# A change to a kernel

A Trainium2 kernel in raw Bass. Each change is traced through the code before it is run; then its result is given, and at the end why.

## The inputs

From the reference program:

~~~python
D_MODEL = 1024
BATCH = 1
SEQ = 512
DEPTH = 1
DEC_BATCH = 8
DEC_SEQ = 16
PAST_LEN = 512
CHUNK = 64
D_CONV = 1024
CONV_W = 3
N_RET_HEADS = 4
RET_DK = 256
RET_DV = 512
D_RET_QK = N_RET_HEADS * RET_DK
D_RET_V = N_RET_HEADS * RET_DV
D_FF = 2816
ROPE_BASE = 10000.0
LN_EPS = 1e-5
GN_EPS = 1e-6
ALPHA = (2 * DEPTH) ** 0.25
BETA = (8 * DEPTH) ** -0.25
SPLITS = (D_CONV, D_CONV, D_CONV, D_RET_QK, D_RET_QK, D_RET_V, D_RET_V, D_MODEL, D_MODEL)
D_IN = sum(SPLITS)
kernel_name = "hybrid_shortconv_retention_macaron_deepnorm_step"
_drawn_inputs = setup_inputs
def setup_inputs(seed: int = 0) -> dict:
    key = jax.random.key(seed)
    ks = jax.random.split(key, 24)
    f32 = jnp.float32
    def nrm(k, shape, scale):
        return jax.random.normal(k, shape, f32) * scale
    def gain(k):
        return 1.0 + nrm(k, (DEPTH, D_MODEL), 0.02)
    def bias(k):
        return nrm(k, (DEPTH, D_MODEL), 0.02)
    col_scale = jnp.concatenate([
        jnp.full((n,), BETA if i in (2, 5) else 1.0, f32) for i, n in enumerate(SPLITS)])
    return {
        "x_prompt": nrm(ks[0], (BATCH, SEQ, D_MODEL), 1.0),
        "x_sample": nrm(ks[1], (DEC_BATCH, DEC_SEQ, D_MODEL), 1.0),
        "cache_conv": nrm(ks[2], (DEPTH, DEC_BATCH, CONV_W - 1, D_CONV), 1.0),
        "state_ret": nrm(ks[3], (DEPTH, DEC_BATCH, N_RET_HEADS, RET_DK, RET_DV), 1.0),
        "ln1_g": gain(ks[4]),
        "ln1_b": bias(ks[5]),
        "ffn1_w_up": nrm(ks[6], (DEPTH, D_MODEL, 2 * D_FF), D_MODEL ** -0.5),
        "ffn1_w_down": nrm(ks[7], (DEPTH, D_FF, D_MODEL), BETA * D_FF ** -0.5),
        "w_in": nrm(ks[8], (DEPTH, D_MODEL, D_IN), D_MODEL ** -0.5) * col_scale,
        "conv_w": nrm(ks[9], (DEPTH, CONV_W, D_CONV), CONV_W ** -0.5),
        "w_conv_br": nrm(ks[10], (DEPTH, D_CONV, D_MODEL), BETA * D_CONV ** -0.5),
        "w_ret_br": nrm(ks[11], (DEPTH, D_RET_V, D_MODEL), BETA * D_RET_V ** -0.5),
        "w_out": nrm(ks[12], (DEPTH, D_MODEL, D_MODEL), BETA * D_MODEL ** -0.5),
        "ln2_g": gain(ks[13]),
        "ln2_b": bias(ks[14]),
        "ffn2_w_up": nrm(ks[15], (DEPTH, D_MODEL, 2 * D_FF), D_MODEL ** -0.5),
        "ffn2_w_down": nrm(ks[16], (DEPTH, D_FF, D_MODEL), BETA * D_FF ** -0.5),
        "ln3_g": gain(ks[17]),
        "ln3_b": bias(ks[18]),
    }
def setup_inputs(seed=0):
    import zlib
    import numpy as np
    out = dict(_drawn_inputs(seed))
    spreads = {}
    factors = {'ln2_g': 2.717, 'ln2_b': 2.836, 'ln3_g': 2.875, 'ln3_b': 2.903}
    for name, (base, spread) in spreads.items():
        noise = np.random.default_rng([zlib.crc32(name.encode()), seed]).standard_normal(out[name].shape)
        drawn = base * np.exp(spread * noise) if base else spread * noise
        out[name] = __import__('jax').numpy.asarray(drawn.astype(out[name].dtype))
    for name, factor in factors.items():
        out[name] = (out[name] * factor).astype(out[name].dtype)
    return out
~~~

## The kernel

This version passes the check below. Parts that the changes do not touch are left out, as marked.

~~~python
from contextlib import ExitStack
import concourse.bass as bass
import numpy as np
from concourse import mybir
D = 1024
NP, NS_, TS = 512, 8, 16
NT = NP + NS_ * TS
TT = NT // 128
PT = NP // 128
HALF = NT // 2
KT = D // 128
D_FF = 2816
FT = D_FF // 128
PAIRS = 10
GROUPS = (2, 4, 4, 4, 4, 4)
# ... lines 16 to 20 left out
EARLY = 3
FIRST_UNITS = 3
FIRST_HI = 4
# ... lines 24 to 30 stand in the diff
FFN_CHUNKS = 4 + FT
QUADS = 2 * PAIRS
NQRAW = 2
# ... lines 34 to 52 stand in the diff
QUAD_COUNT = (QUADS, len(PROJECTIONS), QUADS)
QUAD_START = (0, QUADS, QUADS + len(PROJECTIONS))
QUAD_GROUP = (4, len(PROJECTIONS), 4)
PROJ = QUAD_START[1]
PROJ_BANKS = 2 * 4 + 3 * QUADS + 2 * TT * len(GROUPS) + 2 * TT + 2 * 4
HEADS_BANKS = PROJ_BANKS + 3 * len(PROJECTIONS) + 1 + 2 * 2 + 2 * KT
def stage_of(n):
    return sum(n >= at for at in QUAD_START[1:])
# ... lines 61 to 70 left out
def swishes(q):
    return sum(is_swish(p) for p in range(q))
# ... lines 73 to 76 left out
def spills(q, parity):
    return sum(is_spilled(p) for p in range(parity, q, 2))
def gates_made(q):
    return 4 + sum(is_gate(p) for p in range(q + 1))
# ... lines 81 to 83 left out
    def __init__(self, at=0):
        self.at = at
# ... lines 86 to 89 left out
    def add(self, k=1):
        self.at += k
# ... lines 92 to 128 left out
def chained(n, product):
    stage = stage_of(n)
    return 4 * QUAD_START[stage] + LINK[stage][local(n), product] + 1
def operand(n, what):
    stage = stage_of(n)
# ... lines 134 to 142 left out
def build_layer(nc, a):
# ... lines 144 to 146 left out
    with ctx:
        def sb(name, shape, dt=f32):
            return ctx.enter_context(nc.sbuf_tensor(name, shape, dt))
        def sem(name):
            return ctx.enter_context(nc.semaphore(name))
        z = sb("z", [128, TT, D])
        xh_at = (nc.sbuf_base + 31) // 32 * 32
        xh = sb("xh", [128, KT, NT], f32r)
        xl_at = (nc.sbuf_base + 31) // 32 * 32
        xl = sb("xl", [128, KT, NT], f32r)
        assert xl_at == xh_at + 4 * KT * NT
        raw_at = (nc.sbuf_base + 31) // 32 * 32
        raw = sb("raw", [128, NSPL, D])
        wl = nc.alloc_sbuf_tensor_at("wl", [128, NSPL, D], f32r, offset=raw_at)
        wh = sb("wh", [128, NSPL, D], f32r)
# ... lines 162 to 174 left out
        class Region:
            def __init__(self, at=slab):
                self.at = at
            def take(self, name, shape, dt=f32):
                at = self.at
                self.at += -(-4 * int(np.prod(shape[1:])) // 32) * 32
                assert self.at <= end, (name, self.at, end)
                return nc.alloc_sbuf_tensor_at(name, shape, dt, offset=at)
            def level_with(self, other_at):
                self.at += (other_at - self.at) % LEVEL
# ... lines 185 to 217 left out
        om = Region(og_at)
        ogh, ogl = om.take("ogh", [128, 4, NT], f32r), om.take("ogl", [128, 4, NT], f32r)
        qx = hm.take("qx", [128, 2, 144])
        gate_r = Region(xh_at).take("gate_r", [128, KT, NT])
        mix = Region(xl_at).take("mix", [128, KT, NT])
# ... lines 223 to 225 left out
        kd, on5 = Region(hm.at).take("kd", [128, TT, DK]), hm.take("on5", [128, DV])
# ... lines 227 to 232 left out
        ogt = Region(hm.at).take("ogt", [128, 1280])
        sc = hm.take("sc", [128, 1424])
        rot = Region(rot_at).take("rot", [128, 2, NT])
        on = Region(hm.at).take("on", [128, 5, DV])
        qkr = Region(hm.at)
# ... lines 238 to 240 left out
        rope = Region(hm.at).take("rope", [128, 2, NT])
        sk = Region(og_at)
        k4 = [sk.take(n, [128, DK], f32r) for n in ("k4h", "k4l")]
        sv = Region(hm.at + 2 * 4 * NT)
        v4 = [sv.take(n, [128, DV], f32r) for n in ("v4h", "v4l")]
        sg = hm.take("sg", [128, 4, NT])
        z_kept = Region(sums_at).take("z_kept", [128, TT, D])
        y = Region(sums_at).take("y", [128, TT, D])
        squares = t32[:, :, 0:D]
        cm = Region(sums_at)
# ... lines 251 to 262 stand in the diff
            return wh[:, s, :] if s < NSPL else wh_x[s - NSPL][:, :]
# ... lines 264 to 276 stand in the diff
        quad_hi, quad_ready = sem("quad_hi"), sem("quad_ready")
        chain_full, chain_copied = sem("chain_full"), sem("chain_copied")
        y_full = sem("y_full")
        c22_made, quad_summed = sem("c22_made"), sem("quad_summed")
        sig_made, h_summed, h_hi = sem("sig_made"), sem("h_summed"), sem("h_hi")
        t_summed, t_hi, t_ready = sem("t_summed"), sem("t_hi"), sem("t_ready")
        chunk_used = sem("chunk_used")
# ... lines 284 to 302 left out
        z_ready = sem("z_ready")
# ... lines 304 to 317 left out
        def cols(k, w, of):
            return of[:, k * w:(k + 1) * w]
# ... lines 320 to 337 left out
        def pair(b):
            return ps[:, b:b + 2, 0:HALF]
# ... lines 340 to 343 left out
        def gated_parts(n):
            dp, pt = (n // 2, n % 2) if n < 4 else (n - 4, None)
            dvs = slice(2 * dp, 2 * dp + 2)
            if n < 4:
                def part(t):
                    return t[:, dvs, 256 * pt:256 * pt + 256].rearrange("p k (t r) -> p t k r", t=2)
                tmp = ogt[:, 512 * pt:512 * pt + 512].rearrange("p (t k r) -> p t k r", t=2, k=2)
                return part(ogh), part(ogl), tmp, part(sg)
            at = 1024 if n == 4 else 0
            return (ogh[:, dvs, NP:NT], ogl[:, dvs, NP:NT],
                    ogt[:, at:at + 256].rearrange("p (k r) -> p k r", k=2), sg[:, dvs, NP:NT])
        U_V, U_K, U_SC, U_O0, U_OP, U_G, U_T = 0, 5, 10, 14, 15, 19, 21
# ... lines 356 to 366 stand in the diff
            def load(n):
# ... lines 368 to 387 stand in the diff
                if n == QUAD_START[stage] + QUAD_COUNT[stage] + (NQRAW if stage == 0 else 0):
                    return
                for part, what in ((0, S3), (1, A22)):
                    slot = 2 * (n % NQRAW) + part
                    if n >= NQRAW:
                        sync.wait_ge(quad_ready, operand(n - NQRAW, what))
                    sync.dma_start(qraw[:, slot, :], a["quads"][2 * n + part]).then_inc(quad_loaded[slot], 16)
                qk.add()
            def load_x(n):
                half, ks = X_PIECES[n]
                c, f = slice(half * HALF, (half + 1) * HALF), slice(ks[0], ks[-1] + 1)
                sync.dma_start(xin[:, f, c], a["x_T"][:, f, c]).then_inc(x_in[n], 16)
            def ffn(k):
                if k == 0:
                    load_x(0)
                load(1)
# ... lines 404 to 407 left out
                load(2)
                if k == 1:
                    sync.wait_ge(merged_ready, KT)
                    for slot in range(4):
                        sync.wait_ge(state_out[slot], 32 * H)
                load_quad(2 * k)
                load_quad(2 * k)
                load(3)
                for g in range(1, len(GROUPS)):
                    load(2)
                    load_quad(2 * k)
                    load(1)
                    for _ in range(3):
                        load_quad(2 * k)
                    load(1)
            def spill(q):
                if not is_spilled(q):
                    return
                what, j = PROJECTIONS[q]
                if is_gate(q):
                    sync.wait_ge(gate_made, gates_made(q))
                    at = 2 * int(what[2])
                    dst = a["gate_c" if what[1] == "c" else "gate_r"][:, at:at + 2, :]
                elif is_swish(q):
# ... lines 432 to 434 left out
                           a["swish"][h0:h1 + 1, :, m0, :].rearrange("h p c -> p h c"))
                else:
                    sync.wait_ge(psum_free, PROJ_BANKS + 3 * (q + 1))
# ... lines 438 to 448 stand in the diff
                sync.dma_start(a["gate_c"][:, 0:2, :], yr[:, 0:2, :]).then_inc(gates_saved, 16)
                sync.dma_start(a["gate_r"][:, 0:2, :], yr[:, 2:4, :]).then_inc(gates_saved, 16)
# ... lines 451 to 453 left out
                load(2)
# ... lines 455 to 462 left out
                load(KT - 3)
            def head_loads(i):
                load(HEAD_CHUNKS - 2)
# ... lines 466 to 473 left out
            for i in range(H - 1):
                head_loads(i)
                load(2)
# ... lines 477 to 480 left out
            for n in range(KT // 2):
                ms = slice(2 * n, 2 * n + 2)
                sync.dma_start(gate_r[:, ms, :], a["gate_r"][:, ms, :]).then_inc(gate_r_in[n], 16)
                sync.dma_start(mix[:, ms, :], a["mix"][:, ms, :]).then_inc(mix_in[n], 16)
                if n in (0, 2):
                    load(1)
            load(KT)
# ... lines 488 to 490 left out
            for half in range(2):
                sync.wait_ge(y_done, 2 + half)
                sync.dma_start(cols(half, 512, y_rows(TT - 1)), cols(half, 512, y[:, TT - 1, :])).then_inc(y_out, 16)
            assert (ck.at, qk.at) == (CHUNKS, sum(QUAD_COUNT))
        @block.gpsimd
        def _(pool):
            ck, hk, qk = Count(FIRST_HI), Count(FIRST_HI), Count()
            def high(n):
# ... lines 499 to 540 stand in the diff
                if n == QUAD_START[stage] + QUAD_COUNT[stage]:
                    return
                c0, c1 = 2 * (n % NQRAW), 2 * (n % NQRAW) + 1
# ... lines 544 to 550 left out
                    pool.wait_ge(quad_ready, operand(n - 1, S3))
                pool.tensor_tensor(qs[:, 2, :], qraw[:, c0, 0:512], qraw[:, c0, 512:1024],
                                   ALU.add).then_inc(pool_sums, 1)
# ... lines 554 to 570 stand in the diff
                    high(ck(3))
                    for part in range(3):
                        sums(2 * k)
                        if (g, part) == (len(GROUPS) - 1, 2):
                            pool.wait_ge(c22_made, QUAD_START[2 * k] + QUADS - 1)
                        low()
                    sums(2 * k)
# ... lines 578 to 588 stand in the diff
                    sums(1)
                    low()
                for _ in range(len(PROJECTIONS) - 5):
# ... lines 592 to 594 left out
            for _ in range(KT - 1 + H * HEAD_CHUNKS + KT - 1):
                high(ck(2))
                low()
            low()
# ... lines 599 to 604 left out
        def _(pe):
            ck, bk, hr, zr, hd, kc = (Count() for _ in range(6))
            owed = [False]
            def mm(out, lhs, rhs, start, stop, adds=False):
                ins = nc.tensor.matmul(out, lhs, rhs, start=start, stop=stop, skip_group_check=adds)
                if owed[0]:
                    owed[0] = False
                    ins.then_inc(chunk_used, 1)
# ... lines 613 to 623 left out
            def chunk():
                s = slot_of(ck.at)
                ck.add()
                if ck() > FIRST_HI:
                    pe.wait_ge(chunk_split, ck(-FIRST_HI))
                elif ck() > 1:
                    pe.wait_ge(first_low, ck(1))
                return s
            def idle_products(n, b):
                for _ in range(n):
                    mm(ps[:, b, 0:HALF], ones[:, 0:128], ones[:, :], True, True)
            def unit(w_of, x_hi, x_lo, kts, x_wait=None):
                b = bank(2)
                for half in range(2):
                    c = slice(half * HALF, (half + 1) * HALF)
                    for k in range(kts):
                        if x_wait:
                            x_wait(half, k)
                        last = mm3(ps[:, (b + half) % 8, 0:HALF], w_of(k), (x_hi[:, k, c], x_lo[:, k, c]),
                                   k == 0, k == kts - 1)
                    last.then_inc(psum_full, 1)
            def by_halves(own, w_ofs, x, kts, before_half, chunk_each=False, before_unit=None,
                          before_k=None):
                for half in range(2):
                    before_half(half)
                    c = slice(half * HALF, (half + 1) * HALF)
                    for u, w_of in enumerate(w_ofs):
                        if before_unit:
                            before_unit(half, u)
                        for k in range(kts):
                            if before_k:
                                before_k(half, u, k)
                            last = mm3(ps[:, (own + 2 * u) % 8 + half, 0:HALF], w_of(k),
                                       (x[0][:, k, c], x[1][:, k, c]), k == 0, k == kts - 1)
# ... lines 658 to 673 stand in the diff
                owed[0] = True
            def natural(n_chunks, l_hi, l_lo, before=None, led=None):
                b0 = bk.at - LEAD if led is not None else bk.at
                def product(s, k, t):
                    if k == 0:
                        bank()
                    tok, kk = slice(t * 128, (t + 1) * 128), k % 2
                    last = mm3(ps[:, (b0 + t) % 8, :], (l_hi[:, k, tok], l_lo[:, k, tok]),
                               (cols(kk, 512, w_hi(s)), cols(kk, 512, w_lo(s))),
# ... lines 683 to 685 left out
                for c in range(n_chunks):
                    leads = led is not None and c == 0
                    s = led if leads else chunk()
                    for kk in range(2):
                        if before and not leads:
                            before(2 * c + kk)
                        for t in range(LEAD if leads else 0, TT):
                            product(s, 2 * c + kk, t)
# ... lines 694 to 707 stand in the diff
                    for kk in range(2):
                        pe.wait_ge(merged_ready, 2 * c + kk + 1)
                        for t in range(TT):
                            product(s, 0, 2 * c + kk, t)
                    owed[0] = True
                pe.wait_ge(merged_ready, KT)
                parts = []
                for half, c in [(0, KT // 2 - 1)] + [(1, c) for c in range(KT // 2)]:
                    parts.append((chunk(), half, c))
# ... lines 717 to 723 stand in the diff
                    owed[0] = True
# ... lines 725 to 738 stand in the diff
                        product(led, 0, kk, t)
                owed[0] = by_tile
                parts = [] if by_tile else [(led, 0, 0)]
                for n, (half, k0) in enumerate(((1, 0), (0, 2), (1, 2))):
                    parts.append((chunk(), half, k0))
                    if n:
                        pe.wait_ge(h_ready, h0 + 4)
                    for t in range(EARLY):
                        for kk in range(2):
                            product(parts[-1][0], half, k0 + kk, t)
                if by_tile:
                    for t in range(EARLY, TT):
                        for s, half, k0 in parts:
# ... lines 752 to 758 stand in the diff
                        owed[0] = True
                bk.add(2 * TT - LEAD)
            def first_down():
                slots, b0 = [], bk.at
                def product(n, t, k):
                    tok = slice(t * 128, (t + 1) * 128)
                    last = mm3(ps[:, (b0 + n * TT + t) % 8, :], (hh[:, k, tok], hl[:, k, tok]),
                               (cols(k, 512, w_hi(slots[n])), cols(k, 512, w_lo(slots[n]))), k == 0, k == 1)
# ... lines 767 to 769 left out
                for k in range(2):
                    pe.wait_ge(h_ready, hr(k + 1))
                    for n, t in wide:
                        if k == 0:
                            if t == 0:
                                slots.append(chunk())
                            bank()
                        product(n, t, k)
                        if k == 1 and (n, t) == (0, TT - 1):
                            owed[0] = True
# ... lines 780 to 783 left out
                owed[0] = True
            def lead_down():
                pe.wait_ge(h_ready, hr(2))
                s = chunk()
                for t in range(LEAD):
                    b, tok = bank(), slice(t * 128, (t + 1) * 128)
                    for kk in range(2):
                        mm3(ps[:, b, :], (hh[:, kk, tok], hl[:, kk, tok]),
# ... lines 792 to 809 left out
            def quad(n):
# ... lines 811 to 814 left out
                if local(n) == 0:
                    pe.wait_ge(t_ready, 4 * stage_of(n) + 4)
# ... lines 817 to 827 left out
                elif stage_of(n) == 1:
                    unit_of_chunk()
# ... lines 830 to 838 left out
            def x_piece(half, k):
                for n, (h, ks) in enumerate(X_PIECES):
# ... lines 841 to 844 left out
            def ffn(first):
                if not first:
                    first_units()
                if first:
# ... lines 849 to 858 stand in the diff
                    if g:
                        for q in range(4):
                            led = quad(n)
# ... lines 862 to 865 left out
                    elif g < len(GROUPS) - 1:
# ... lines 867 to 869 left out
                    else:
                        last_down(led, h0, not first)
                    hr.add(tiles)
            def to_T(pieces):
                kept = zr.at // TT * 2 * TT
                for t, q in pieces:
                    b = bank()
                    if q == 0:
                        zr.add()
                        pe.wait_ge(z_ready, zr())
                    for k in range(4):
                        last = nc.tensor.transpose(cols(k, 128, ps[:, transposed_bank(b, t, q), :]),
                                                   cols(4 * q + k, 128, z[:, t, :]), ident[:, :])
                        if owed[0]:
                            owed[0] = False
                            last.then_inc(chunk_used, 1)
# ... lines 886 to 893 left out
            def first_units():
                own, kept = bk.at, (zr.at - EARLY) * 2
                slots = []
# ... lines 897 to 921 left out
            def transposed(srcs, done=True):
                b = bank()
                for k, src in enumerate(srcs):
                    last = nc.tensor.transpose(cols(k, 128, ps[:, b, :]), src, ident[:, :])
                    if owed[0]:
                        owed[0] = False
                        last.then_inc(chunk_used, 1)
# ... lines 929 to 956 left out
            def head(i):
# ... lines 958 to 986 left out
                for dp in range(2):
                    for t in range(0, PT, 2):
                        transposed([cols(2 * dp + k, 128, on[:, 1 + t + n, :]) for n in range(2) for k in range(2)])
                cross(1, i)
                assert bk.at - u0 == U_SP
                for d in range(2):
                    b = bank()
                    c = slice(d * 128, (d + 1) * 128)
# ... lines 995 to 998 left out
                assert bk.at - u0 == U_T5
                pe.wait_ge(psum_free, u0 + U_O1 + 1)
                for dp in range(2):
                    transposed([cols(2 * dp + k, 128, o) for k in range(2) for o in (on[:, 0, :], on5[:, :])])
                assert bk.at - u0 == U_S1A
                state_products(1, (0, 1))
                assert bk.at - u0 == U_OUT
                for m in range(4):
                    s = chunk()
                    w_ofs = [lambda k, u=u: (cols(2 * k + u, 128, w_hi(s)), cols(2 * k + u, 128, w_lo(s)))
# ... lines 1009 to 1012 left out
                    else:
                        for w_of in w_ofs:
                            unit(w_of, ogh, ogl, 4)
                    owed[0] = True
                    if m == 0:
                        state_products(1, (2, 3))
# ... lines 1019 to 1025 stand in the diff
                unit_of_chunk()
                unit_of_chunk(zh, zl, lambda half, k: pe.wait_ge(conv_ready, k + 1))
                for _ in range(KT - 1):
                    unit_of_chunk(zh, zl)
# ... lines 1030 to 1033 left out
            assert bk.at == HEADS_BANKS
# ... lines 1035 to 1039 left out
            assert ck.at == CHUNKS
        @block.scalar
        def _(act):
            bk, root, ad, sn, hi, kept = (Count() for _ in range(6))
# ... lines 1044 to 1054 left out
            def ln_load(k):
                act.dma_start(lng[:, :], a[f"ln{k}_g"].to_broadcast([128, D])).then_inc(ln_in, 16)
                act.dma_start(lnb[:, :], a[f"ln{k}_b"].to_broadcast([128, D])).then_inc(ln_in, 16)
# ... lines 1058 to 1068 left out
            def chain_copy(n, product, out, **kw):
                act.wait_ge(chain_full, chained(n, product))
                copy(out, ps[:, roles[n][0], 0:HALF], **kw).then_inc(chain_copied, 1)
# ... lines 1072 to 1076 left out
            def x_hi_parts(stage):
                for j, t in enumerate((0, 2, 1, 3)):
                    act.wait_ge(t_summed, 4 * stage + j + 1)
# ... lines 1080 to 1176 left out
            def to_T(pieces):
                copied = []
                for t, q in pieces:
                    b = transposed_bank(full(), t, q)
                    part = slice(4 * q, 4 * q + 4), slice(t * 128, (t + 1) * 128)
# ... lines 1182 to 1184 left out
                for part, x in copied:
                    kept.add()
                    act.wait_ge(x_low, kept())
                    copy(xin[:, part[0], part[1]], x).then_inc(x_kept, 1)
# ... lines 1189 to 1192 left out
            def first_hi_part(c, part=slice(0, D)):
                act.wait_ge(raw_loaded[c % NSPL], 16 * (c // NSPL + 1))
                copy(wh[:, c % NSPL, part], raw[:, c % NSPL, part]).then_inc(first_hi, 1)
# ... lines 1196 to 1205 left out
            act.wait_ge(chunk_split, FFN_CHUNKS - FIRST_HI)
# ... lines 1207 to 1254 left out
            def merge_hi(ms):
                for m in ms:
                    act.wait_ge(merged_sum, m + 1)
                    copy(xh[:, m, :], yr[:, m, :]).then_inc(merged_hi, 1)
# ... lines 1259 to 1273 left out
            def head(i):
# ... lines 1275 to 1311 left out
                def gated_hi(n):
                    act.wait_ge(psum_free, bk(1))
                    hi, _, tmp, _ = gated_parts(n)
# ... lines 1315 to 1352 left out
            act.wait_ge(z_ready, 2 * TT)
# ... lines 1354 to 1380 left out
        def _(dve):
# ... lines 1382 to 1398 left out
            def split(hi, lo, x):
                step(V.tensor_copy(hi, x))
                after()
                return tt(lo, x, hi.bitcast(f32), ALU.subtract)
            def quad_lo_part(n, what):
                lo.add()
                assert lo.at == operand(n, what)
                dve.wait_ge(quad_hi, lo())
                tt(quad_slot(wql, what), quad_source(n, what), quad_slot(wqh, what).bitcast(f32),
                   ALU.subtract).then_inc(quad_ready, 1)
# ... lines 1409 to 1418 left out
            def x_sums(stage):
                dve.wait_ge(psum_free, bk())
                b11, b12 = xin[:, 0:4, 0:HALF], xin[:, 0:4, HALF:NT]
                b21, b22 = xin[:, 4:8, 0:HALF], xin[:, 4:8, HALF:NT]
                n1, n2, t3, t4 = (four(t32[:, j, :]) for j in range(4))
# ... lines 1424 to 1429 stand in the diff
                dve.wait_ge(t_summed, t0 + 3)
                V.scalar_tensor_tensor(out=t4, in0=n2, scalar=-1.0, in1=b21, op0=ALU.mult,
                                       op1=ALU.subtract).then_inc(t_summed, 1)
            def x_lo_parts(stage, js=range(4)):
                dve.wait_ge(t_summed, 4 * stage + 4)
                for j, t in list(enumerate((0, 2, 1, 3)))[js[0]:js[-1] + 1]:
                    dve.wait_ge(t_hi, 4 * stage + j + 1)
                    tt(tl[:, t, :], t32[:, t, :], th[:, t, :].bitcast(f32), ALU.subtract).then_inc(t_ready, 1)
            def plain_tile(u):
# ... lines 1439 to 1448 left out
                tt(hl[:, u, :], h32[:, :], hh[:, u, :].bitcast(f32), ALU.subtract).then_inc(h_ready, 1)
            def h_lo_part(n):
# ... lines 1451 to 1454 left out
                tt(by_tile(hl[:, at:at + 2, :]), quad_tile(1), by_tile(h.bitcast(f32)),
                   ALU.subtract).then_inc(h_ready, 2)
# ... lines 1457 to 1470 left out
            def conv_sample(j):
                def seqs(v, m):
                    return tile(v, m)[:, NP:NT].rearrange("p (s r) -> p s r", s=NS_)
                parts = [(seqs(ccbuf, m), seqs(cy, m), cache[:, 2 * j + m, :, :], 2 * j + m) for m in range(2)]
# ... lines 1475 to 1511 left out
            def quad(n):
# ... lines 1513 to 1536 left out
                tt(c[:, 3, :], pu[:, n % 2, 2, :], ps[:, w, 0:HALF], ALU.subtract).then_inc(c22_made, 1)
# ... lines 1538 to 1546 left out
                tt(c[:, 0:2, :], pu[:, n % 2, 0:2, :], ps[:, y:y + 2, 0:HALF], ALU.add).then_inc(psum_free, banks_of(n))
# ... lines 1548 to 1578 left out
            def projections():
# ... lines 1580 to 1596 left out
                for k in range(KT):
                    dve.wait_ge(conv_hi, k + 1)
                    tt(zl[:, k, :], yr[:, k, :], zh[:, k, :].bitcast(f32), ALU.subtract).then_inc(conv_ready, 1)
# ... lines 1600 to 1683 left out
            def scale_and_shift(tiles):
                for t in tiles:
# ... lines 1686 to 1688 left out
                    V.scalar_tensor_tensor(out=z[:, t, :], in0=z[:, t, :], scalar=rt[:, 2, t:t + 1],
                                           in1=lnb[:, :], op0=ALU.mult, op1=ALU.add).then_inc(z_ready, 1)
# ... lines 1691 to 1773 left out
            def to_T(pieces):
                for t, q in pieces:
                    b = transposed_bank(full(), t, q)
                    act_result()
                    part = slice(4 * q, 4 * q + 4), slice(t * 128, (t + 1) * 128)
                    tt(xl[:, part[0], part[1]], ps[:, b, :].rearrange("p (a b) -> p a b", a=4),
                       xh[:, part[0], part[1]].bitcast(f32), ALU.subtract).then_inc(x_low, 1)
            def first_low_part(c, made, part=slice(0, D)):
                dve.wait_ge(first_hi, made)
                tt(wl[:, c % NSPL, part], raw[:, c % NSPL, part], wh[:, c % NSPL, part].bitcast(f32),
                   ALU.subtract).then_inc(first_low, 1)
            V.memset(ones[:, :].bitcast(f32), 1.0).then_inc(ones_made, 1)
            for n, (half, ks) in enumerate(X_PIECES):
                c, f = slice(half * HALF, (half + 1) * HALF), slice(ks[0], ks[-1] + 1)
                act_result()
                tt(xl[:, f, c], xin[:, f, c], xh[:, f, c].bitcast(f32), ALU.subtract).then_inc(x_ready, 1)
# ... lines 1790 to 1799 left out
            def normalise(b, c, out):
                V.tensor_scalar(out, ps[:, b, :], mv[:, c, 0:1], rt[:, 2, c:c + 1],
                                ALU.subtract, ALU.mult).then_inc(psum_free, 1)
# ... lines 1803 to 1815 left out
            def gated_lo(n):
                act_result()
                hi, lo, tmp, _ = gated_parts(n)
                step(tt(lo, tmp, hi.bitcast(f32), ALU.subtract))
            def head(i):
# ... lines 1821 to 1825 left out
                for t in range(TT):
                    b = full()
                    act_result(1 if t < PT else 2)
                    hi, lo = (vh[:, t, :], vl[:, t, :]) if t < PT else (v4[0][:, :], v4[1][:, :])
                    tt(lo, ps[:, b, :], hi.bitcast(f32), ALU.subtract).then_inc(psum_free, 1)
# ... lines 1831 to 1853 left out
                for t in (PT, *range(PT)):
                    hi, lo = (knh[:, t, :], knl[:, t, :]) if t < PT else (k4[0][:, :], k4[1][:, :])
# ... lines 1856 to 1872 left out
                for half in range(2):
                    act_result()
                    s, b = cols(half, HALF, sg[:, SWISH_TILES, :]), full()
                    tt(s, ps[:, b, 0:HALF], s, ALU.mult).then_inc(psum_free, 1)
# ... lines 1877 to 1933 left out
                def merge_lo(m):
                    dve.wait_ge(merged_hi, m + 1)
                    tt(xl[:, m, :], yr[:, m, :], xh[:, m, :].bitcast(f32), ALU.subtract).then_inc(merged_ready, 1)
# ... lines 1937 to 1989 left out
    half = DK // 2
# ... lines 1991 to 2037 left out
    for first, units in (("gc", (0, 1)), ("gr", (0, 1, 6, 7))):
# ... lines 2039 to 2047 left out
    for half in range(2):
# ... lines 2049 to 2096 left out
~~~

## The check

Each version is built for the chip and then run in the instruction-level simulator with its race detector on. The run must end, and the outputs must be finite and agree with the reference within bounds. A version can fail by a data race, a semaphore race, a deadlock, NaN or inf, wrong values, a read of memory that it has not written, or a refusal by the build. The simulator fills memory that was never written with NaN and refuses most reads of bytes that still belong to an earlier tile.

## Change 1, to the kernel above

~~~diff
--- before.py
+++ after.py
@@ -24,7 +24,7 @@
 IDLE_START, IDLE_UNITS = 24, 8
 LEVEL = 512
 ADDED = 2
-LATE_AT = (FIRST_UNITS - 1, 5)
+LATE_AT = (FIRST_UNITS - 1, 7)
 LEAD = 1
 X_PIECES = [(half, range(k, k + 2)) for half in range(2) for k in range(0, KT, 2)]
 NSPL = 3
@@ -34,19 +34,34 @@
 HEAD_CHUNKS = 9
 SWISH_TILES = 3
 GATE_UNITS = 6
-SPLIT_AT = 3
 CHUNKS = 2 * FFN_CHUNKS + GATE_UNITS + KT + H * HEAD_CHUNKS + KT
 HEAD_BANKS = 62
-SPLIT = (FFN_CHUNKS + SPLIT_AT, CHUNKS - FFN_CHUNKS + SPLIT_AT)
-EXTRA = (FFN_CHUNKS - 1, CHUNKS - FFN_CHUNKS - 2, CHUNKS - FFN_CHUNKS - 1)
-EXTRA_SLOT = dict(zip(EXTRA, (NSPL, NSPL, NSPL + 1)))
-RING = [c for c in range(CHUNKS) if c not in EXTRA]
-def turn(c):
-    return RING.index(c)
+SECOND, LAST = FFN_CHUNKS, CHUNKS - FFN_CHUNKS
+DOWN_PARTS, OUT_PARTS = 4, KT // 2 + 1
+DOWN_LATE, OUT_LATE = (2, 0, 1, 3), (1, 0, 3, 4, 2)
+EXTRA_SLOT = {SECOND - DOWN_PARTS + 2: NSPL, SECOND: NSPL,
+              LAST - OUT_PARTS + 1: NSPL, LAST - OUT_PARTS + 2: NSPL + 1, LAST: NSPL}
+FIRST_IN_DEAD = (SECOND - DOWN_PARTS + 2, LAST - OUT_PARTS + 1, LAST - OUT_PARTS + 2)
+def slots():
+    ring, out = 0, []
+    for c in range(CHUNKS):
+        out.append(EXTRA_SLOT[c] if c in EXTRA_SLOT else ring % NSPL)
+        ring += c not in EXTRA_SLOT
+    return out
+def release_order():
+    return ([c for c in range(SECOND - DOWN_PARTS)] + [SECOND - DOWN_PARTS + n for n in DOWN_LATE] +
+            [c for c in range(SECOND, LAST - OUT_PARTS)] + [LAST - OUT_PARTS + n for n in OUT_LATE] +
+            [c for c in range(LAST, CHUNKS)])
+SLOTS, RELEASES = slots(), release_order()
+def released(c):
+    return RELEASES.index(c) + 1
 def slot_of(c):
-    return EXTRA_SLOT[c] if c in EXTRA else turn(c) % NSPL
+    return SLOTS[c]
 def used_before(c):
-    return RING[turn(c) - NSPL] + 1 if turn(c) >= NSPL else 0
+    earlier = [e for e in range(c) if SLOTS[e] == SLOTS[c]]
+    return released(earlier[-1]) if earlier else 0
+def loads_of_slot(c, start=0):
+    return sum(SLOTS[e] == SLOTS[c] for e in range(start, c + 1))
 PROJECTIONS = [(what, j) for j, more in enumerate((("s0", "s1", "gc1"), ("s2", "s3", "gr1"), ("s4", "gc2", "gr2"),
                                                  ("s5", "gc3")))
                for what in ("cc", "ch", "q", "k") + more + ("cb",)]
@@ -251,12 +266,12 @@
         zh, zl = cm.take("zh", [128, KT, NT], f32r), cm.take("zl", [128, KT, NT], f32r)
         xt = Region(sums_at + 4 * 16 * HALF)
         xt.level_with(xh_at)
+        t_at = [xt.at + 16 * HALF * n for n in range(4)]
         raw_x, wl_x, wh_x = [], [], []
-        for n in range(2):
-            raw_x_at = xt.at
-            raw_x.append(xt.take(f"raw_x{n}", [128, D]))
-            wl_x.append(Region(raw_x_at).take(f"wl_x{n}", [128, D], f32r))
-            wh_x.append(xt.take(f"wh_x{n}", [128, D], f32r))
+        for n, (raw_at, hi_at) in enumerate(((t_at[3], t_at[1]), (t_at[0], t_at[2]))):
+            raw_x.append(Region(raw_at).take(f"raw_x{n}", [128, D]))
+            wl_x.append(Region(raw_at).take(f"wl_x{n}", [128, D], f32r))
+            wh_x.append(Region(hi_at).take(f"wh_x{n}", [128, D], f32r))
         def w_raw(s):
             return raw[:, s, :] if s < NSPL else raw_x[s - NSPL][:, :]
         def w_hi(s):
@@ -264,13 +279,9 @@
         def w_lo(s):
             return wl[:, s, :] if s < NSPL else wl_x[s - NSPL][:, :]
         ps = ctx.enter_context(nc.psum_tensor("ps", [128, 8, 512], f32))
-        raw_loaded = [sem(f"raw_loaded{i}") for i in range(NSPL)]
-        hi_loaded = [sem(f"hi_loaded{i}") for i in range(NSPL)]
-        raw_extra, hi_extra = ([sem(f"{name}_extra{n}") for n in range(len(EXTRA))] for name in ("raw", "hi"))
+        raw_loaded = [sem(f"raw_loaded{i}") for i in range(NSPL + 2)]
+        hi_loaded = [sem(f"hi_loaded{i}") for i in range(NSPL + 2)]
         chunk_split = sem("chunk_split")
-        raw_half, hi_half, low_half = ([sem(f"{name}_half{n}") for n in range(len(SPLIT))]
-                                       for name in ("raw", "hi", "low"))
-        halves = slice(0, D // 2), slice(D // 2, D)
         first_hi, first_low = sem("first_hi"), sem("first_low")
         quad_loaded = [sem(f"quad_loaded{i}") for i in range(2 * NQRAW)]
         pool_sums, dve_sums = sem("pool_sums"), sem("dve_sums")
@@ -356,11 +367,13 @@
         U_O1, U_SP, U_T5, U_S1A, U_OUT, U_S1B, U_S0 = 25, 26, 28, 30, 34, 38, 54
         assert U_S0 == U_S1B + 4 + 2 * KT - 4
         assert U_S0 + 8 == HEAD_BANKS
-        def extra_free(engine, c):
-            if c == EXTRA[0]:
+        def slot_free(engine, c):
+            if c == FIRST_IN_DEAD[0]:
                 engine.wait_ge(chain_full, chained(QUADS - 1, P4))
-            else:
+            elif c in FIRST_IN_DEAD:
                 engine.wait_ge(psum_full, HEADS_BANKS + H * HEAD_BANKS)
+            elif used_before(c):
+                engine.wait_ge(chunk_used, used_before(c))
         @block.sync
         def _(sync):
             ck, qk = Count(), Count()
@@ -368,20 +381,8 @@
                 for _ in range(n):
                     c = ck.at
                     r = slot_of(c)
-                    if c in EXTRA:
-                        extra_free(sync, c)
-                        sync.dma_start(w_raw(r), a["weights"][c]).then_inc(raw_extra[EXTRA.index(c)], 16)
-                        ck.add()
-                        continue
-                    if used_before(c):
-                        sync.wait_ge(chunk_used, used_before(c))
-                    if c in SPLIT:
-                        sync.dma_start(raw[:, r, halves[0]], a["weights"][c][:, halves[0]]
-                                       ).then_inc(raw_half[SPLIT.index(c)], 16)
-                        sync.dma_start(raw[:, r, halves[1]], a["weights"][c][:, halves[1]]
-                                       ).then_inc(raw_loaded[r], 16)
-                    else:
-                        sync.dma_start(raw[:, r, :], a["weights"][c]).then_inc(raw_loaded[r], 16)
+                    slot_free(sync, c)
+                    sync.dma_start(w_raw(r), a["weights"][c]).then_inc(raw_loaded[r], 16)
                     ck.add()
             def load_quad(stage):
                 n = qk.at
@@ -438,11 +439,11 @@
                     dst = a["qk"][j, "qk".index(what)]
                 sync.dma_start(dst, tiles_of(ctp[q % 2])).then_inc(spilled[q % 2], 16)
             def projections():
-                load(3)
+                load(4)
                 for t0, t1 in ((0, EARLY), (EARLY, TT)):
                     sync.wait_ge(z_ready, t1)
                     sync.dma_start(a["z_scratch"][:, t0:t1, :], z[:, t0:t1, :]).then_inc(z_saved, 16)
-                load(3)
+                load(2)
                 load_quad(1)
                 load(1)
                 sync.wait_ge(gate_made, 4)
@@ -499,42 +500,16 @@
                 while hk.at < min(n, CHUNKS):
                     c = hk.at
                     r = slot_of(c)
-                    if c in EXTRA:
-                        extra_free(pool, c)
-                        pool.dma_start(w_hi(r), a["weights"][c]).then_inc(hi_extra[EXTRA.index(c)], 16)
-                        hk.add()
-                        continue
-                    if used_before(c):
-                        pool.wait_ge(chunk_used, used_before(c))
-                    if c in SPLIT:
-                        pool.dma_start(wh[:, r, halves[0]], a["weights"][c][:, halves[0]]
-                                       ).then_inc(hi_half[SPLIT.index(c)], 16)
-                        pool.dma_start(wh[:, r, halves[1]], a["weights"][c][:, halves[1]]
-                                       ).then_inc(hi_loaded[r], 16)
-                    else:
-                        pool.dma_start(wh[:, r, :], a["weights"][c]).then_inc(hi_loaded[r], 16)
+                    slot_free(pool, c)
+                    pool.dma_start(w_hi(r), a["weights"][c]).then_inc(hi_loaded[r], 16)
                     hk.add()
             def low():
                 c = ck.at
                 high(c + 1)
                 r = slot_of(c)
-                part = slice(0, D)
-                if c in EXTRA:
-                    pool.wait_ge(raw_extra[EXTRA.index(c)], 16)
-                    pool.wait_ge(hi_extra[EXTRA.index(c)], 16)
-                    pool.tensor_tensor(w_lo(r), w_raw(r), w_hi(r).bitcast(f32), ALU.subtract).then_inc(chunk_split, 1)
-                    ck.add()
-                    return
-                if c in SPLIT:
-                    n, part = SPLIT.index(c), halves[1]
-                    pool.wait_ge(raw_half[n], 16)
-                    pool.wait_ge(hi_half[n], 16)
-                    pool.tensor_tensor(wl[:, r, halves[0]], raw[:, r, halves[0]], wh[:, r, halves[0]].bitcast(f32),
-                                       ALU.subtract).then_inc(low_half[n], 1)
-                pool.wait_ge(raw_loaded[r], 16 * (turn(c) // NSPL + 1))
-                pool.wait_ge(hi_loaded[r], 16 * (turn(c) // NSPL + 1 - len(range(r, FIRST_HI, NSPL))))
-                pool.tensor_tensor(wl[:, r, part], raw[:, r, part], wh[:, r, part].bitcast(f32),
-                                   ALU.subtract).then_inc(chunk_split, 1)
+                pool.wait_ge(raw_loaded[r], 16 * loads_of_slot(c))
+                pool.wait_ge(hi_loaded[r], 16 * loads_of_slot(c, FIRST_HI))
+                pool.tensor_tensor(w_lo(r), w_raw(r), w_hi(r).bitcast(f32), ALU.subtract).then_inc(chunk_split, 1)
                 ck.add()
             def sums(stage):
                 n = qk.at
@@ -554,17 +529,19 @@
                 qk.add()
             def ffn(k):
                 if k == 1:
-                    high(ck(3))
+                    high(ck(4))
                     pool.wait_ge(z_ready, TT + EARLY)
                     low()
                     low()
                     low()
                 sums(2 * k)
                 if k == 1:
-                    high(ck(2))
+                    pool.wait_ge(z_ready, 2 * TT)
                     low()
                 high(ck(2))
                 low()
+                if k == 1:
+                    pool.wait_ge(t_ready, 4 * 2 + 1)
                 low()
                 sums(2 * k)
                 for g in range(1, len(GROUPS)):
@@ -578,11 +555,12 @@
                     low()
             def projections():
                 sums(1)
-                high(ck(3))
+                high(ck(4))
                 pool.wait_ge(z_ready, EARLY)
                 low()
                 low()
                 low()
+                pool.wait_ge(z_ready, TT)
                 low()
                 sums(1)
                 for _ in range(3):
@@ -658,16 +636,6 @@
                         if half == 1:
                             last.then_inc(psum_full, 2)
                             owed[0] = chunk_each
-            def unit_of_halves():
-                s, n = slot_of(ck.at), SPLIT.index(ck.at)
-                ck.add()
-                def half_wait(half, k):
-                    if (half, k) == (0, 0):
-                        pe.wait_ge(low_half[n], 1)
-                    if (half, k) == (0, KT // 2):
-                        pe.wait_ge(chunk_split, ck(-FIRST_HI))
-                unit(lambda k: (cols(k, 128, w_hi(s)), cols(k, 128, w_lo(s))), xh, xl, KT, half_wait)
-                owed[0] = True
             def unit_of_chunk(x_hi=xh, x_lo=xl, x_wait=None):
                 s = chunk()
                 unit(lambda k: (cols(k, 128, w_hi(s)), cols(k, 128, w_lo(s))), x_hi, x_lo, KT, x_wait)
@@ -694,14 +662,16 @@
                     owed[0] = True
             def out_products():
                 b0 = bk.at
+                done = {}
                 def product(s, half, k, t):
                     at = last_bank(t, half)
-                    if k == 0:
+                    n = done[t, half] = done.get((t, half), 0) + 1
+                    if n == 1:
                         pe.wait_ge(psum_free, b0 + at - 7)
                     tok, kk = slice(t * 128, (t + 1) * 128), k % 2
                     last = mm3(ps[:, (b0 + at) % 8, :], (xh[:, k, tok], xl[:, k, tok]),
-                               (cols(kk, 512, w_hi(s)), cols(kk, 512, w_lo(s))), k == 0, k == KT - 1)
-                    if k == KT - 1:
+                               (cols(kk, 512, w_hi(s)), cols(kk, 512, w_lo(s))), n == 1, n == KT)
+                    if n == KT:
                         last.then_inc(psum_full, 1)
                 for c in range(KT // 2 - 1):
                     s = chunk()
@@ -717,7 +687,8 @@
                     for t in range(EARLY):
                         for kk in range(2):
                             product(parts[-1][0], half, 2 * c + kk, t)
-                for s, half, c in parts:
+                assert len(parts) == OUT_PARTS
+                for s, half, c in [parts[n] for n in OUT_LATE]:
                     for t in range(EARLY, TT):
                         for kk in range(2):
                             product(s, half, 2 * c + kk, t)
@@ -725,14 +696,16 @@
                 bk.add(2 * TT)
             def last_down(led, h0, by_tile):
                 b0 = bk.at - LEAD
+                done = {(t, 0): 2 for t in range(LEAD)}
                 def product(s, half, k, t):
                     at = last_bank(t, half)
-                    if k == 0 and (half or t >= LEAD):
+                    n = done[t, half] = done.get((t, half), 0) + 1
+                    if n == 1:
                         pe.wait_ge(psum_free, b0 + at - 7)
                     tok, kk = slice(t * 128, (t + 1) * 128), k % 2
                     last = mm3(ps[:, (b0 + at) % 8, :], (hh[:, k, tok], hl[:, k, tok]),
-                               (cols(kk, 512, w_hi(s)), cols(kk, 512, w_lo(s))), k == 0, k == 3)
-                    if k == 3:
+                               (cols(kk, 512, w_hi(s)), cols(kk, 512, w_lo(s))), n == 1, n == 4)
+                    if n == 4:
                         last.then_inc(psum_full, 1)
                 for kk in range(2):
                     for t in range(LEAD, TT if by_tile else EARLY):
@@ -752,7 +725,8 @@
                             for kk in range(2):
                                 product(s, half, k0 + kk, t)
                 else:
-                    for s, half, k0 in parts:
+                    assert len(parts) == DOWN_PARTS
+                    for s, half, k0 in [parts[n] for n in DOWN_LATE]:
                         for t in range(EARLY, TT):
                             for kk in range(2):
                                 product(s, half, k0 + kk, t)
@@ -849,10 +823,7 @@
                     pe.wait_ge(ones_made, 1)
                     idle_products(IDLE_START, 0)
                 for u in range(0 if first else FIRST_UNITS, 4):
-                    if first:
-                        unit_of_chunk(x_wait=x_piece if u == 0 else None)
-                    else:
-                        unit_of_halves()
+                    unit_of_chunk(x_wait=x_piece if first and u == 0 else None)
                 n = 0 if first else QUAD_START[2]
                 for g, tiles in enumerate(GROUPS):
                     led = None
@@ -1019,7 +990,7 @@
                 state_products(0, range(4))
             def projections():
                 first_units()
-                unit_of_halves()
+                unit_of_chunk()
                 assert bk.at == PROJ_BANKS
                 for q in range(len(PROJECTIONS)):
                     quad(PROJ + q)
@@ -1424,6 +1395,8 @@
                 t0 = 4 * stage
                 tt(n1, b11, b12, ALU.subtract).then_inc(t_summed, 1)
                 tt(t3, b22, b12, ALU.subtract).then_inc(t_summed, 1)
+                if stage:
+                    dve.wait_ge(chunk_used, released((SECOND, LAST)[stage - 1]))
                 dve.wait_ge(t_summed, t0 + 1)
                 V.scalar_tensor_tensor(out=n2, in0=n1, scalar=-1.0, in1=b22, op0=ALU.mult,
                                        op1=ALU.subtract).then_inc(t_summed, 1)
~~~

### Trace

1. The hunks, in order.
- `LATE_AT` goes from k=5 to k=7 of unit 2.
- `SPLIT`, `EXTRA` and `turn` go; `SLOTS`, `RELEASES` and `loads_of_slot` come, and `used_before` gets a new body.
- `raw_x`, `wl_x` and `wh_x` are placed on tiles `t_at[0..3]`.
- The semaphores for halves and extras go; `raw_loaded` and `hi_loaded` grow to 5.
- `extra_free` becomes `slot_free`.
- The sync `load` is simplified, and projections use load(4)/load(2).
- Pool `high`/`low` are simplified; Pool `ffn` and `projections` gain waits on `z_ready` and `t_ready`.
- `unit_of_halves` goes.
- `out_products` and `last_down` count products per bank and run the late parts in a new order.
- PE uses `unit_of_chunk`.
- DVE `x_sums` waits on `chunk_used`.

2. Constants. FT = 22, so FFN_CHUNKS = 26. CHUNKS = 52+6+8+36+8 = 110, SECOND = 26, LAST = 84. `EXTRA_SLOT` = {24:3, 26:3, 80:3, 81:4, 84:3} and `FIRST_IN_DEAD` = (24, 80, 81). The old first extra chunk was 25; now it is 24.

3. Slots. Chunks 0..23 take c%3, 24→3, 25→0, 26→3, 27→1, 28→2, 29→0. Near the end: 79→2, 80→3, 81→4, 82→0, 83→1, 84→3, 85→2, 86→0, 87→1.

4. Releases. The order is 0..21, 24, 22, 23, 25, 26.., 80, 79, 82, 83, 81, 84... Hence `used_before` gives 25→22, 26→23 (chunk 24), 27→24 (chunk 22), 28→25 (chunk 23), 29→26, and later 84→80, 85→81, 86→82, 87→83. Does this agree with PE? `DOWN_LATE` = (2,0,1,3) over chunks 22..25 gives 24, 22, 23, 25; `OUT_LATE` over 79..83 gives 80, 79, 82, 83, 81. They agree, and each threshold is below what the reader itself needs.

5. Load counts. `loads_of_slot(c, FIRST_HI)` leaves out chunks 0..3, whose high parts ACT makes (`first_hi`). For chunk 4, slot 1: raw needs 32 and hi needs 16. The old formula gave 16*(2 - 1) = 16 for hi. For chunk 24, slot 3, both need 16. These counts close.

6. Accumulation flags. In `last_down`, `done` starts at 2 for the lead tile, half 0, so n=3 and n=4 come next and stop falls on n=4. For late tiles, part 2 is (half 0, k0=2), so half 0 runs k=2,3 and then k=0,1 from part 0; start falls on n==1. Half 1 runs (1,0) and then (1,2). Each bank gets one start and one stop. The same count works to 8 in `out_products`. The order of a sum changes, not its terms.

7. Chunk 24 now needs `slot_free`: `if c == FIRST_IN_DEAD[0]: engine.wait_ge(chain_full, chained(QUADS - 1, P4))`, with QUADS-1 = 19. Where does Pool meet it? In Pool `ffn(0)`, `ck` and `hk` start at FIRST_HI = 4. For k=0: `sums(0)`, `high(ck(2))` = high(6), lows 4 and 5, `sums(0)`. Each group then runs `high(ck(3))`, three times `sums; low`, then `sums; low`, which is four lows and four sums.

8. Trips. g=1 starts with ck=6 and calls high(9); g=3 starts with ck=14 and calls high(17). g=5 starts with ck = 6+16 = 22 and calls high(25). Inside `high`, `while hk.at < min(n, CHUNKS)` covers c = 22, 23 and 24. For c = 24, Pool runs the wait of step 7 before its DMA.

9. Which sums has Pool issued by then? The two before the loop are quads 0 and 1; groups 1 to 4 give 2..17. Quads 18 and 19 are due in g=5, at parts 0 and 1, after `high(ck(3))` in Pool's program order. `sums` is what issues `pool.tensor_tensor(qs[:, 2, :], qraw...)` with `then_inc(pool_sums, 1)` for a quad. So Pool waits for a product of quad 19 before issuing the operand sums of quads 18 and 19.

10. Can `chain_full` reach that value anyway? PE runs `for q in range(4): led = quad(n)` in groups 1..5, so quads 16..19 belong to g=5. `chained(19, P4)` is 4*0 + LINK[19, P4] + 1, the position of a product of quad 19. The LINK table is left out, but the call names a product of that quad, and the wait exists so that the quad operands in this memory are dead. Quad 19 is formed from `qs`, whose sums Pool has not issued. PE stops in quad 18 or 19, and Pool is held. This closes a cycle.

11. Was the cycle there before? Old `high(25)` at g=5 took 22, 23 and 24, all in the ring (24 waited on `chunk_used` only). The extra chunk 25 came in the last `low()` through `high(c + 1)`, after all sums. Moving the extra from 25 to 24 brings it inside `high(ck(3))`, and that line is unchanged.

12. Sync has the same fault. Printed loads in `ffn(0)`: 1+2+3 = 6, then 4 per group, 26 in total, which equals FFN_CHUNKS. At g=5: `load(2)` is 22 and 23, `load_quad` is quad 18, and `load(1)` is chunk 24, which waits on quad 19's P4. The three `load_quad` calls after it bring quads 19, 20 and 21. By the printed calls quad 19's raw weights are not issued, although lines 404 to 407 are left out. Step 9 alone suffices.

13. Do other engines break it? Increments of `chain_full` come from PE on the chain, and nothing printed signals it otherwise. Pool's wait stands in its own in-order stream, so later sums cannot pass it. The existing wait on `c22_made` before part 2's `low` comes after sums 18 and 19, so it is harmless.

14. The later changes, briefly. In `projections`, `high(ck(4))` with ck=26 covers 26..29, whose releases go to 26; all are of chunks that stage 0's last down products use. The DVE wait is `released(26)` = 27 before `n2`. DVE forms the sums in order 0, 2, 1, 3 (`n1`, `t3`, then `n2`, `t4`), so tiles 1 and 3 follow that wait, matching slot 3 at `t_at[1]` and `t_at[3]`. Each 4096-byte part plus alignment under 512 fits in 5120 bytes. What `sums_at + 4 * 16 * HALF` holds stands in lines left out. These places are reached only after the stop.

15. Weighing. The cycle of steps 8 to 10 does not depend on timing: Pool always waits for quad 19 before issuing sums 18 and 19, and it happens in the first FFN. Step 12 independently points to the same halt. Slot races or wrong values in later stages would come after it. The forecast is a deadlock.

Verdict before the run: it deadlocks (chance of passing: 4 in 100).

### Result

The version deadlocked.

~~~text
DeadlockException: Deadlock detected!
simulate(): machine quiescent with 5 timeline(s) still parked — deadlock:
  Core 0: DVE waits for PL, PL waits for PE, PE waits for DVE.
  Core 0: DVE is stuck at I-17314 (EventSemaphore, just before kernel.py:1369): pool_sums (Sem117) is 36 and must be >= 37. PL I-935 (TensorTensor, kernel.py:523) would add 1, but comes 2 instructions after I-931, where PL is stuck; 105 more instructions would add to it.
  Core 0: PL is stuck at I-931 (DMACopy, kernel.py:504): chain_full (Sem121) is 71 and must be >= 80. PE I-4262 (Matmult, kernel.py:587) would add 1, but comes 12 instructions after I-4250, where PE is stuck; 212 more instructions would add to it.
  Core 0: PE is stuck at I-4250 (EventSemaphore, just before kernel.py:587): quad_ready (Sem120) is 106 and must be >= 107. DVE I-17317 (TensorTensor, kernel.py:1369) would add 1, but comes 2 instructions after I-17314, where DVE is stuck; 319 more instructions would add to it.
  Core 0: SP is stuck at I-244 (DMACopy, kernel.py:385): chain_full (Sem121) is 71 and must be >= 80. PE I-4262 (Matmult, kernel.py:587) would add 1, but comes 12 instructions after I-4250, where PE is stuck; 212 more instructions would add to it.
  Core 0: ACT is stuck at I-14521 (EventSemaphore, just before kernel.py:1096): psum_free (Sem134) is 106 and must be >= 109. DVE I-17320 (TensorTensor, kernel.py:1369) would add 3, but comes 4 instructions after I-17314, where DVE is stuck; 341 more instructions would add to it.
~~~

## Trying a fix

Steps 7 to 12 found it: PL and SP both park at `chain_full` 71 of 80, on chunk 24. DVE lacks `pool_sums` 37, two PL instructions later; PE lacks `quad_ready` 107. In the last group, both queues must issue quad 19's work before chunk 24.

~~~diff
--- before.py
+++ after.py
@@ -418,8 +418,9 @@
                     load(2)
                     load_quad(2 * k)
-                    load(1)
+                    late = (k, g) == (0, len(GROUPS) - 1)
+                    load(0 if late else 1)
                     for _ in range(3):
                         load_quad(2 * k)
-                    load(1)
+                    load(2 if late else 1)
             def spill(q):
                 if not is_spilled(q):
@@ -546,5 +547,5 @@
                 sums(2 * k)
                 for g in range(1, len(GROUPS)):
-                    high(ck(3))
+                    high(ck(2 if (k, g) == (0, len(GROUPS) - 1) else 3))
                     for part in range(3):
                         sums(2 * k)
~~~

Pool now reaches chunk 24 in part 2's `low()`, after the sums of quads 18 and 19; Sync reaches it after `load_quad` has taken quads 19 to 21. Chunks 22 and 23 still come earlier, and Sync's loads still total 26. The main risk is a second fault that the halt hid: the new slots in `t_at`, the release order, or the `t_ready` wait in `ffn(1)`, whose neighbours are partly left out. Chance of passing: 73 in 100.

The patched version passed the check.

The run confirms that the halt is gone and that the rest of the first FFN and the later stages pass (not run on a chip). The patch cures the fault by reordering issue; neither hunk was run alone.

## Why change 1 failed

The deciding rule is in the code and the message: each engine runs its own stream in order, so a wait that precedes work which its own signal needs is never met. A chip would hang too.

The trace in hindsight. Steps 7 to 10 decided it: `high(25)` reaches chunk 24 ahead of the sums of quads 18 and 19. One remark in step 10 is not borne out: "PE stops in quad 18 or 19". Current value, next increment and remaining increments give 284 for `chain_full` and 426 for `quad_ready`, four and six for each of the 71 quads; the missing values 72 and 107 do not exceed the totals of quads 0 to 17 (72 and 108), so PE may still stand in quad 17. The cycle does not depend on this.

Step 10 rested on the left-out LINK table; the required value 80 settles it. Step 12 rested partly on left-out lines 404 to 407; SP stuck on the same wait at I-244 confirms that SP halts there. The patched version reorders both streams. The failing run did not reach the places of step 14; the patched version ran through them and passed.

To carry over. When a chunk number changes its buffer and with it its wait, find every prefetch that now reaches that number on each issuing engine, and check that all the work which the awaited signal needs and which that engine issues itself comes earlier in that engine's stream.
